# A change to a kernel

A Trainium2 kernel in raw Bass. Each change is traced through the code before it is run; then its result is given, and at the end why.

## The inputs

From the reference program:

~~~python
D_MODEL = 1024
BATCH = 1
SEQ = 256
DEPTH = 1
HEAD_DIM = 64
DIL_PAIRS = ((128, 1), (512, 4), (2048, 16))
DIL_HEADS_PER_GROUP = 4
DIL_HEADS = DIL_HEADS_PER_GROUP * len(DIL_PAIRS)
DIL_WIDTH = DIL_HEADS * HEAD_DIM
DIL_OUT_WIDTH = DIL_HEADS_PER_GROUP * HEAD_DIM
SWA_WINDOW = 128
SWA_Q_HEADS = 8
SWA_KV_HEADS = 2
SWA_Q_WIDTH = SWA_Q_HEADS * HEAD_DIM
SWA_KV_WIDTH = SWA_KV_HEADS * HEAD_DIM
ROPE_THETA = 500000.0
ROPE_DIM = HEAD_DIM // 4
D_FF = 4 * D_MODEL
BLOCK = 128
EPS = 1e-6
NEG = -1e30
IN_SIZES = (DIL_WIDTH, DIL_WIDTH, DIL_WIDTH, SWA_Q_WIDTH, SWA_KV_WIDTH, SWA_KV_WIDTH, D_MODEL, D_MODEL)
IN_WIDTH = sum(IN_SIZES)
DEPTH_2 = 2
MIX_WIDTH = D_MODEL
DIFF_WIDTH = MIX_WIDTH // 2
DIFF_HEADS = DIFF_WIDTH // (2 * HEAD_DIM)
SWA_WIDTH = MIX_WIDTH - DIFF_WIDTH
SWA_Q_HEADS_2 = SWA_WIDTH // HEAD_DIM
SWA_GROUP = SWA_Q_HEADS_2 // SWA_KV_HEADS
WINDOW = 128
D_FF_2 = ((8 * D_MODEL // 3 + 127) // 128) * 128
ROPE_THETA_2 = 10000.0
LN_EPS = 1e-5
def setup_inputs(seed=0):
    out = dict(first_inputs(seed))
    for name, value in second_inputs(seed + 1).items():
        if name != "x":
            out[name + "_2"] = value
    return out
def setup_inputs(seed=0):
    import zlib
    import numpy as np
    out = dict(_drawn_inputs(seed))
    spreads = {}
    factors = {'ln1_g': 8.0,
     'q_norm_a': 8.0,
     'k_norm_a': 8.0,
     'q_norm_b': 8.0,
     'k_norm_b': 8.0,
     'sinks': 64.0,
     'ln2_g': 9.488,
     'diff_lambda_2': 2.891,
     'diff_subln_g_2': 8.0,
     'swa_sink_2': 64.0}
    for name, (base, spread) in spreads.items():
        noise = np.random.default_rng([zlib.crc32(name.encode()), seed]).standard_normal(out[name].shape)
        drawn = base * np.exp(spread * noise) if base else spread * noise
        out[name] = __import__('jax').numpy.asarray(drawn.astype(out[name].dtype))
    for name, factor in factors.items():
        out[name] = (out[name] * factor).astype(out[name].dtype)
    return out
~~~

## The kernel

This version passes the check below. Parts that the changes do not touch are left out, as marked.

~~~python
import math
from contextlib import ExitStack
import numpy as np
import concourse.bass as bass
from concourse import mybir
P = 128
TOK = 256
TT = TOK // P
DM = 1024
KD = DM // P
HD = 64
N1 = 5120
# ... lines 13 to 18 left out
DK2, DV2, SQ2, SK2, SV2 = 512, 1024, 1536, 2048, 2176
# ... lines 20 to 35 left out
BW = 512
# ... lines 37 to 45 left out
DIL_ORDER = (0, 2, 1)
# ... lines 47 to 50 left out
FFN_S = FF2 // FFN_H
# ... lines 52 to 56 left out
L_PROJ = 3 * FFN_S
L_WOUT = L_PROJ + P_ALL
L_FFN2 = L_WOUT + 4
L_UNITS = L_FFN2 + 3 * FFN_S
U_ALL = U_LAYER + LAYERS * L_UNITS
UNITS = 16
XT1 = 4
QK1_TILES, QK2_TILES = 17, 13
QK1_BANKS, QK2_BANKS = 9, 7
HALF = UNITS // 2
# ... lines 67 to 73 stand in the diff
ATT_HI = {0: 6, 2: 7, 4: 8, 6: 9, 8: 10, 10: 11, 16: 12, 17: 13, 19: 14}
ATT_LO = {0: (6, 0), 1: (6, 1), 2: (7, 0), 3: (7, 1), 4: (8, 0), 5: (8, 1), 7: (9, 0), 8: (9, 1), 9: (10, 0), 10: (10, 1),
          16: (11, 0), 17: (11, 1), 18: (12, 0), 19: (12, 1), 20: (13, 0), 21: (13, 1), 24: (14, 0)}
ATT_ROPES = {0: (P_DQ, 0), 2: (P_DQ, 1), 4: (P_DK, 0), 6: (P_DK, 1)}
def mlp_up(s):
    return U_MLP + (4 * s - 2 if s else 0)
def mlp_down(s):
    return U_MLP + (4 * s + 4 if s < MLP_S - 1 else 4 * s + 2)
def up_index(g):
    return g - 1 if g < MLP_S else g - 2 - (g - MLP_S) // FFN_S
def hid_acts(g):
    return 2 * g if g < 2 else 2 * (g - MLP_S + 1)
def hid_turns(g):
    return 0 if g == 0 else 2 * (1 + (g - MLP_S) // FFN_S)
def ffn_up(s):
    return 3 * s - 1 if s else 0
def ffn_down(s):
    return 3 * s + 4 if s < FFN_S - 1 else 3 * s + 2
FIRST_RING, RING = (0, 1, 2, 3, 4), (2, 3, 5, 6, 0, 1)
SLOT_OF = [FIRST_RING[u % 5] if u < U_MLP else RING[(u - U_MLP) % 6] for u in range(U_ALL)]
def earlier(u):
    return max((v for v in range(u) if SLOT_OF[v] == SLOT_OF[u]), default=None)
# ... lines 96 to 105 left out
AX = mybir.AxisListType
def build(nc, x, positions, ln1_g, w_in, q_norm_a, k_norm_a, q_norm_b, k_norm_b, sinks, w_branch_a,
# ... lines 108 to 124 left out
    with ctx:
        def sb(name, shape, dt=F32, at=None):
            if at is None:
# ... lines 128 to 131 left out
        KB = 1024
# ... lines 133 to 152 left out
        rope = sb("rope", [P, 4, 8 * ROPE2], at=at_rope)
# ... lines 154 to 168 left out
        proj2 = sb("proj2", [P, TT, N2], at=at_att)
        qkt2 = sb("qkt2", [P, QK2_TILES, TOK], at=at_att + 18 * KB)
        ebuf2 = [sb(f"ebuf2_{j}", [P, 2, TOK + 8], at=at_att + 31 * KB + 2112 * j) for j in range(3)]
        ptb2 = [sb(f"ptb2_{j}", [P, 2 * TOK], at=at_att + (38 + 2 * j) * KB) for j in range(2)]
        maps = sb("maps", [P, HALF, TOK], at=at_ln)
        cos2 = sb("cos2", [P, 2, TT, HD], at=at_att + 42 * KB)
        sin2 = sb("sin2", [P, 2, TT, HD], at=at_att + 43 * KB)
        ot_hi = sb("ot_hi", [P, KD, TOK], F32R, at=at_ht)
        ot_lo = sb("ot_lo", [P, KD, TOK], F32R, at=at_spare)
        g_rows = sb("g_rows", [KD, P], at=at_att + 12 * KB)
        where = [little_at]
        def little(name, shape, dt=F32):
# ... lines 181 to 184 left out
        mask = little("mask", [P, 6, TOK], BF16)
        ident = little("ident", [P, P])
# ... lines 187 to 207 left out
        ntop = little("ntop", [P, 4, 2])
# ... lines 209 to 223 left out
        dss = little("dss", [P, TT * 4])
# ... lines 225 to 227 left out
        ps = ctx.enter_context(nc.psum_tensor("ps", [P, 8, BW], F32))
# ... lines 229 to 264 left out
        qk_out = sem("qk_out")
        s_ready = sem("s_ready")
        top_ready = sem("top_ready")
        e_ready = sem("e_ready")
        esink_ready = sem("esink_ready")
        pt_ready = sem("pt_ready")
        pt_out = sem("pt_out")
        o_ready = sem("o_ready")
        o_out = sem("o_out")
# ... lines 274 to 278 left out
        o_act = sem("o_act")
# ... lines 280 to 294 left out
        def load(sp, u, dst, src):
            if EARLIER[u] is not None:
                sp.wait_ge(used, EARLIER[u] + 1)
            sp.dma_start(dst, src).then_inc(loaded[SLOT_OF[u]], 32)
# ... lines 299 to 327 left out
        def load_ln(sp, n, l, j):
            if j == 1:
                sp.wait_ge(o_ready, UNITS * (l + 2))
# ... lines 331 to 412 left out
        def split_hi(act, u):
            j = SLOT_OF[u]
            act.wait_ge(loaded[j], 32 * TURN[u])
            if u < U_BRANCH:
                scaled_hi(act, u, range(4)).then_inc(hi_done, 1)
                return
            act.activation(whi[j][:, :], raw[j][:, :], ACT.Copy).then_inc(hi_done, 1)
        def split_lo(dve, u):
# ... lines 421 to 425 left out
            dve.tensor_tensor(wlo[j][:, :], raw[j][:, :], whi[j][:, :].bitcast(F32), ALU.subtract).then_inc(lo_done, 1)
# ... lines 427 to 456 left out
        def _(pool):
# ... lines 458 to 497 left out
            for l in range(LAYERS):
                q = 3 * l
                norm_pool(pool, q)
                for j in range(HALF):
                    pool.wait_ge(o_act, UNITS * l + HALF + j + 1)
# ... lines 503 to 516 left out
        def xt_act(act, n, tiles=KD, toks=range(TT), banks=XT_BANKS, halves=range(2)):
            for t in toks:
                for b in halves:
                    m = min(4, tiles - 4 * b)
                    act.wait_ge(xt_tr, 4 * n + 2 * t + b + 1)
                    act.activation(xt_hi[:, 4 * b:4 * b + m, t * P:(t + 1) * P], xt_bank(banks, t, b, m),
                                   ACT.Copy).then_inc(xt_hi_done, 1)
        def branch_a_act(act):
            act.wait_ge(xt_tr, 5)
            act.activation(oat_hi[:, :, :], ps[:, 7, :].rearrange("p (k n) -> p k n", k=2), ACT.Copy).then_inc(xt_hi_done, 1)
        def branch_b_act(act, t):
            act.wait_ge(xt_tr, 6 + 2 * t)
            act.activation(xt_hi[:, 2:6, t * P:(t + 1) * P], ps[:, 7, :].rearrange("p (k n) -> p k n", k=4),
                           ACT.Copy).then_inc(xt_hi_done, 1 + t)
        def paired(ap, heads):
            return ap.rearrange("p (g r d) -> p r g d", r=KV, d=HD)[:, heads // 4]
        def read_strip(act, done, parts, banks, func, scale):
            act.wait_ge(used, done)
            for t in range(TT):
                for col, width, dst in parts:
                    src, d = ps[:, banks[t], col:col + width], dst(t)
                    if len(d.shape) == 3:
                        src = src.rearrange("p (g d) -> p g d", d=HD)
                    m = act.activation(d, src, func, scale=scale[:, t:t + 1])
                m.then_inc(proj_out, 1)
        def read_proj1(act, s):
# ... lines 543 to 552 left out
            elif s == 2:
# ... lines 554 to 558 left out
            read_strip(act, 2 * s + 2, parts, (2 * (s % 2), 2 * (s % 2) + 1), ACT.Copy, lrs)
# ... lines 560 to 572 left out
        def read_qk(act, events):
            for e in events:
                m = min(2, QK1_TILES - 2 * e)
                act.wait_ge(qk_tr, e + 1)
                act.activation(qkt1[:, 2 * e:2 * e + m, :],
                               ps[:, qk_bank(e), 0:m * TOK].rearrange("p (k n) -> p k n", k=m),
                               ACT.Copy).then_inc(qk_out, 1)
        scores1 = ps[:, 2:4, :].rearrange("p b n -> p (b n)")
        turned1 = ps[:, 4:6, :].rearrange("p b n -> p (b n)")
        def unit1(u):
            return (u // TT, u % TT) if u < HALF else ((u - HALF) % 4, (u - HALF) // 4)
        def width_of(u):
            return (DIL_G if u < HALF else KV) * P * (unit1(u)[1] + 1)
        def exps(act, u):
            act.wait_ge(top_ready, u + 1)
            i, e = u % 4, ebuf1[u % 3]
            if u < HALF:
                w = width_of(u)
                act.activation(e[:, 0:w], e[:, 0:w], ACT.Exp, bias=ntop[:, i, 0:1],
                               accum_out=den[:, i, 0:1]).then_inc(e_ready, 1)
                return
            w = width_of(u) // KV
            for r in range(KV):
                o = act.activation(e[:, r * w:(r + 1) * w], e[:, r * w:(r + 1) * w], ACT.Exp,
                                   bias=ntop[:, i, r:r + 1], accum_out=den[:, i, r:r + 1])
            o.then_inc(e_ready, 1)
            g = unit1(u)[0]
            for r in range(KV):
                o = act.activation(esink[:, i, r:r + 1], sink1[:, g + 4 * r:g + 4 * r + 1], ACT.Exp,
                                   bias=ntop[:, i, r:r + 1])
            o.then_inc(esink_ready, 1)
        def read_pt(act, u):
            w = width_of(u)
            act.wait_ge(pt_ready, u + 1)
            if u >= 2:
                act.wait_ge(o_ready, u - 1)
            act.activation(ptb1[u % 2][:, 0:w], turned1[:, 0:w], ACT.Copy).then_inc(pt_out, 1)
        def window_unit(f):
            return f // TT, f % TT
# ... lines 612 to 619 stand in the diff
            for r in range(KV):
# ... lines 621 to 649 stand in the diff
                           ACT.Copy).then_inc(qk_out, 1)
        def read_window_v(act, l, t):
            act.wait_ge(rope_read, 8 * l + 3 + t)
            act.activation(proj2[:, t, SV2:SV2 + KV * HD], ps[:, 6 + t, KV * HD:2 * KV * HD], ACT.Copy).then_inc(v_read, 1)
        def read_diff_v(act, l, u, t):
            if t == 0:
                act.wait_ge(dv_tile, l + 1)
            else:
                act.wait_ge(used, u + L_PROJ + P_ALL)
            act.activation(proj2[:, t, DV2:DV2 + BW], ps[:, t, :], ACT.Copy).then_inc(v_read, 1)
        def heads_act(act, n, t):
            act.wait_ge(xt_tr, 4 * n + 2 * t + 2)
            act.activation(ot_hi[:, 0:4, t * P:(t + 1) * P], ps[:, 2 + t, :].rearrange("p (k n) -> p k n", k=4),
                           ACT.Copy).then_inc(xt_hi_done, 2)
        def head_square(act, i):
# ... lines 665 to 668 left out
            act.activation(square1[:, 0:heads * HD], proj1[:, i % 2, col:col + heads * HD], ACT.Square).then_inc(head_sq, 1)
        def rms_act(act, i, toks=range(TT)):
            for t in toks:
                if i > 0:
                    act.wait_ge(res_ready, t + 1)
                act.activation(normed[:, t, :], xres[:, t, :], ACT.Square,
                               accum_out=mv[:, t, 1:2]).then_inc(rms_sum, 1)
        def norm_act(act, q, t):
            act.wait_ge(mean_ready, 2 * q + t + 1)
            act.activation(squares[:, t, :], xres[:, t, :], ACT.Square, bias=nmean[:, t:t + 1],
                           accum_out=mv[:, t, 1:2]).then_inc(var_ready, 1)
# ... lines 680 to 684 left out
        def ht_act(act, g, ffn):
            k = (FFN_H if ffn else BW) // P
            for t in range(TT):
                act.wait_ge(hid_tr, hid_turns(g) + t + 1)
                act.activation(ht_hi[0][:, 0:k, t * P:(t + 1) * P],
                               ps[:, HID_BANKS[t], 0:k * P].rearrange("p (k n) -> p k n", k=k),
                               ACT.Copy).then_inc(ht_hi_done, 1)
# ... lines 692 to 694 left out
        def ffn_act(act, u, g, f, after):
            for j in range(2):
                split_hi(act, u + ffn_up(1) + j)
            act.activation(scratch[:, :], ident[:, 0:1], ACT.Silu)
            hidden_act(act, g, u + ffn_up(0) + 1, True)
            split_hi(act, u + ffn_down(0))
            ht_act(act, g, True)
            for s in range(1, FFN_S - 1):
                split_hi(act, u + ffn_up(s + 1))
                gate_act(act, g + s)
                split_hi(act, u + ffn_up(s + 1) + 1)
                split_hi(act, u + ffn_down(s))
                act.wait_ge(hid_ready, 2 * (g + s) + 2)
                act.activation(ht_hi[s % 2][:, 0:2, :], hidden2, ACT.Copy).then_inc(ht_hi_done, 2)
# ... lines 709 to 713 left out
            for k in range(2):
                act.wait_ge(hid_ready, 2 * (g + e) + k + 1)
                act.activation(ht_hi[e % 2][:, k, :], hidden2[:, k, :], ACT.Copy).then_inc(ht_hi_done, 1)
        @block.scalar
        def _(act):
# ... lines 719 to 747 left out
            for i in range(UNITS + 3):
# ... lines 749 to 762 left out
                if i in STEP_HI:
                    split_hi(act, STEP_HI[i])
            branch_b_act(act, 1)
            split_hi(act, U_WOUT1 + 1)
            xt_act(act, 2, toks=(0,))
            split_hi(act, U_WOUT1 + 2)
            xt_act(act, 2, toks=(1,))
            split_hi(act, U_WOUT1 + 3)
            split_hi(act, mlp_up(0))
            rms_act(act, 1, (0,))
            split_hi(act, mlp_up(0) + 1)
# ... lines 774 to 776 left out
            for j in range(2):
                split_hi(act, mlp_up(1) + j)
            hidden_act(act, 0, mlp_up(0) + 1, False)
            split_hi(act, mlp_down(0))
            ht_act(act, 0, False)
            split_hi(act, mlp_down(0) + 1)
            for s in range(1, MLP_S):
                for j in range(2):
                    if s < MLP_S - 1:
                        split_hi(act, mlp_up(s + 1) + j)
                    act.wait_ge(hid_ready, 2 * s + j + 1)
                    act.activation(ht_hi[s % 2][:, 2 * j:2 * j + 2, :], hidden4[:, 2 * j:2 * j + 2, :],
                                   ACT.Copy).then_inc(ht_hi_done, 1)
                for j in range(2):
                    split_hi(act, mlp_down(s) + j)
            for j in range(2):
                split_hi(act, U_LAYER + j)
            xt_act(act, XT1)
            for l in range(LAYERS):
                u, g, n = U_LAYER + L_UNITS * l, MLP_S + 2 * FFN_S * l, XT1 * (l + 1)
                ffn_act(act, u, g, 2 * l, (u + L_PROJ, u + L_PROJ + 1))
# ... lines 798 to 800 left out
                split_hi(act, u + L_PROJ + 2)
                xt_act(act, n + 1, toks=(1,))
                for v in (3, 4, 5):
                    split_hi(act, u + L_PROJ + v)
                act.activation(scratch[:, :], ident[:, 0:1], ACT.Exp)
                for e in range(2):
                    layer_read_qk(act, l, e, 2 + e, 8 + 2 * e, 2)
                for t in range(TT):
                    read_window_v(act, l, t)
                layer_read_qk(act, l, 2, 4, 12, 1)
                for i in range(STEPS):
                    if i == VALUES_0:
                        read_diff_v(act, l, u, 0)
                    if i == VALUES_1:
# ... lines 815 to 833 stand in the diff
                    norm_act(act, 3 * l + 1, t)
                    xt_act(act, n + 3, toks=(t,), banks=XT_BANKS_MIX)
                last = l == LAYERS - 1
                ffn_act(act, u + L_FFN2, g + FFN_S, 2 * l + 1, () if last else (u + L_UNITS, u + L_UNITS + 1))
                for t in range(TT):
                    norm_act(act, 3 * l + 2, t)
                    if not last:
                        xt_act(act, n + 4, toks=(t,))
        def branch_a_dve(dve):
            dve.wait_ge(xt_hi_done, 5)
            dve.tensor_tensor(oat_lo[:, :, :], ps[:, 7, :].rearrange("p (k n) -> p k n", k=2),
                              oat_hi[:, :, :].bitcast(F32), ALU.subtract).then_inc(xt_lo_done, 1)
        def branch_b_dve(dve, t):
            tok = slice(t * P, (t + 1) * P)
            dve.wait_ge(xt_hi_done, 6 + 2 * t)
            dve.tensor_tensor(xt_lo[:, 2:6, tok], ps[:, 7, :].rearrange("p (k n) -> p k n", k=4),
                              xt_hi[:, 2:6, tok].bitcast(F32), ALU.subtract).then_inc(xt_lo_done, 1 + t)
        def xt_dve(dve, n, tiles=KD, toks=range(TT), banks=XT_BANKS, halves=range(2)):
            for t in toks:
                for b in halves:
                    m = min(4, tiles - 4 * b)
                    ks, tok = slice(4 * b, 4 * b + m), slice(t * P, (t + 1) * P)
                    dve.wait_ge(xt_hi_done, 4 * n + 2 * t + b + 1)
                    dve.tensor_tensor(xt_lo[:, ks, tok], xt_bank(banks, t, b, m),
                                      xt_hi[:, ks, tok].bitcast(F32), ALU.subtract).then_inc(xt_lo_done, 1)
        def maxima(dve, u):
            if u >= 3:
                dve.wait_ge(pt_ready, u - 2)
            dve.wait_ge(s_ready, u + 1)
            i, e, s = u % 4, ebuf1[u % 3], scores1
            if u < HALF:
                w = width_of(u)
                n = w // DIL_G
                dve.tensor_tensor_reduce(e[:, 0:w].rearrange("p (g n) -> p g n", g=DIL_G),
                                         s[:, 0:DIL_G * TOK].rearrange("p (g n) -> p g n", g=DIL_G)[:, :, 0:n],
                                         mask[:, 0:DIL_G, TOK - n:TOK], SCALE, -3e38, ALU.add, ALU.max, top[:, i, 0:1])
                dve.drain()
                dve.tensor_scalar(ntop[:, i, 0:1], top[:, i, 0:1], -1.0, None, ALU.mult).then_inc(top_ready, 1)
# ... lines 872 to 874 left out
            for r in range(KV):
                dve.tensor_tensor_reduce(e[:, r * w:(r + 1) * w], s[:, r * BW:r * BW + w], mask[:, 3, TOK - w:TOK],
                                         SCALE, -3e38, ALU.add, ALU.max, top[:, i, r:r + 1])
            dve.drain()
            dve.scalar_tensor_tensor(ntop[:, i, :], top[:, i, :], -1.0, nsink[:, i, :], ALU.mult, ALU.min).then_inc(top_ready, 1)
        def reciprocals(dve, u):
            i = u % 4
            if u < HALF:
                dve.wait_ge(e_ready, u + 1)
                dve.reciprocal(rden[:, i, 0:1], den[:, i, 0:1])
                return
            dve.wait_ge(esink_ready, u - HALF + 1)
# ... lines 887 to 889 left out
        def read_out(dve, u):
            dve.wait_ge(o_ready, u + 1)
            o, (h, qt) = ps[:, 6, :], unit1(u)
            if u < HALF:
# ... lines 894 to 899 left out
            m.then_inc(o_out, 1)
        def rotate_out(dve, l, part, t, bank, ready):
            heads = 2 if part == P_SKV else 8
            col = {P_SQ: SQ2, P_SKV: SK2, P_DQ: 0, P_DK: DK2}[part]
            x = ps[:, bank, 0:heads * HD].rearrange("p (h d) -> p h d", d=HD)
            c, s = (z[:, 0 if part in (P_SQ, P_DQ) else 1, t:t + 1, :].to_broadcast([P, heads, HD]) for z in (cos2, sin2))
            t1, t2 = (rope[:, 2 * j:2 * j + 2, :].rearrange("p j n -> p (j n)")[:, 0:heads * HD] for j in range(2))
# ... lines 907 to 911 left out
            dst = proj2[:, t, col:col + heads * HD]
# ... lines 913 to 922 left out
        def rope_tables2(dve):
            for j, scale in enumerate((SCALE, 1.0)):
                for h in range(2):
                    cols = slice(h * ROPE2, (h + 1) * ROPE2)
                    dve.tensor_scalar(cos2[:, j, :, cols], cosb[:, :, ROPE1:ROPES], scale, None, ALU.mult)
                    dve.tensor_scalar(sin2[:, j, :, cols], sinb[:, :, ROPE1:ROPES], scale if h == 0 else -scale, None, ALU.mult)
            dve.tensor_scalar(neg_sink2[:, :, :], sink2[:, :, :], -1.0, None, ALU.mult)
        def layer_max(dve, l, f):
            b, i, e, s = UNITS * (l + 1), f % 4, ebuf2[f % 3], layer_set(f)
            if f >= 3:
                dve.wait_ge(pt_ready, b + f - 2)
# ... lines 934 to 949 stand in the diff
            dve.reciprocal(rden[:, i, :], den[:, i, :])
            dve.drain()
            if f < HALF:
                dve.tensor_scalar(e[:, 1, 0:TOK], e[:, 1, 0:TOK], rden[:, i, 1:2], None, ALU.mult)
                m = dve.tensor_scalar(e[:, 0, 0:TOK], e[:, 0, 0:TOK], rden[:, i, 0:1], None, ALU.mult)
            else:
                dve.tensor_scalar(e[:, 1, 0:TOK], e[:, 1, 0:TOK], rden[:, i, 1:2], lam[:, l:l + 1], ALU.mult, ALU.mult)
                dve.drain()
# ... lines 958 to 969 stand in the diff
            dve.scalar_tensor_tensor(proj2[:, t, h * 2 * HD:(h + 1) * 2 * HD], ps[:, out_bank(f), 0:P],
                                     drs[:, f - HALF:f - HALF + 1], subg[:, l, :], ALU.mult, ALU.mult).then_inc(o_out, 1)
            if h == 3:
                dve.drain().then_inc(xt_src, 2)
        def heads_dve(dve, n, t):
            tok = slice(t * P, (t + 1) * P)
            dve.wait_ge(xt_hi_done, 4 * n + 2 * t + 2)
            dve.tensor_tensor(ot_lo[:, 0:4, tok], ps[:, 2 + t, :].rearrange("p (k n) -> p k n", k=4),
                              ot_hi[:, 0:4, tok].bitcast(F32), ALU.subtract).then_inc(xt_lo_done, 2)
        def sum_squares(dve, i):
            heads = NORMS[i][0]
            dve.wait_ge(head_sq, i + 1)
            dve.tensor_reduce(ssum[:, 0:heads], square1[:, 0:heads * HD].rearrange("p (h d) -> p h d", d=HD),
                              AX.X, ALU.add).then_inc(head_ss, 1)
        def norm_heads(dve, i):
# ... lines 985 to 999 left out
            tmp = [rope[:, j, 0:heads * ROPE1].rearrange("p (h d) -> p h d", d=ROPE1) for j in range(4)]
            c, s = (z[:, t:t + 1, 0:ROPE1].to_broadcast([P, heads, ROPE1]) for z in (cosb, sinb))
            rotate(dve, v[:, :, 0:ROPE1], v[:, :, ROPE1:2 * ROPE1], c, s, *tmp).then_inc(roped, 1)
        def rms_dve(dve, i, toks=range(TT)):
            dve.wait_ge(g_loaded, 16)
            for t in toks:
                dve.wait_ge(rms_rstd, 2 * i + t + 1)
                for h in range(2):
                    cols = slice(h * BW, (h + 1) * BW)
# ... lines 1009 to 1016 left out
        def ht_dve(dve, g, ffn):
            k = (FFN_H if ffn else BW) // P
            for t in range(TT):
                tok = slice(t * P, (t + 1) * P)
                dve.wait_ge(ht_hi_done, 2 * g + t + 1)
                dve.tensor_tensor(ht_lo[0][:, 0:k, tok], ps[:, HID_BANKS[t], 0:k * P].rearrange("p (k n) -> p k n", k=k),
                                  ht_hi[0][:, 0:k, tok].bitcast(F32), ALU.subtract).then_inc(ht_lo_done, 1)
        def up_sum(dve, j, k, n):
            b = UP_BANKS[j] + k
            return dve.tensor_reduce(hid_a[:, j, k * TOK:(k + n) * TOK].rearrange("p (k n) -> p k n", k=n),
                                     ps[:, b:b + n, :].rearrange("p k (j n) -> p k n j", j=2), AX.X, ALU.add)
        def ht_rest(dve, g, par, k, n, src, done, by):
            dve.wait_ge(ht_hi_done, 2 * g + done)
            dve.tensor_tensor(ht_lo[par][:, k:k + n, :], src, ht_hi[par][:, k:k + n, :].bitcast(F32),
                              ALU.subtract).then_inc(ht_lo_done, by)
# ... lines 1032 to 1072 left out
        def norm_dve(dve, q, n, y, u, ffn, last=False):
            def add(t, h):
                xs, src = xres[:, t, h * BW:(h + 1) * BW], ps[:, 4 + 2 * t + h if ffn else 4 * h + t, :]
# ... lines 1076 to 1081 left out
                dve.scalar_tensor_tensor(xs, src, (0.5 if ffn else 1.0) / ALPHA, xs, ALU.mult, ALU.add,
                                         accum_out=sums[:, t, h:h + 1])
# ... lines 1084 to 1145 left out
        def lambdas_sums(dve):
            dve.tensor_tensor(dprod[:, :, :, :], dlam[:, :, 0:4:2, :], dlam[:, :, 1:4:2, :], ALU.mult)
            dve.drain()
            dve.tensor_reduce(dsum[:, :, :], dprod[:, :, :, :], AX.X, ALU.add).then_inc(lam_sum, 1)
# ... lines 1150 to 1157 left out
        def _(dve):
# ... lines 1159 to 1226 left out
            def add_branches(t, h, done):
                cols = slice(h * BW, (h + 1) * BW)
                if done is not None:
# ... lines 1230 to 1262 left out
            for t in range(TT):
                for h in range(2):
                    cols = slice(h * BW, (h + 1) * BW)
# ... lines 1266 to 1272 left out
            for l in range(LAYERS):
                u, g, n, q = U_LAYER + L_UNITS * l, MLP_S + 2 * FFN_S * l, XT1 * (l + 1), 3 * l
                y, last = 4 + 8 * l, l == LAYERS - 1
                ffn_dve(dve, u, g, (u + L_PROJ, u + L_PROJ + 1))
                norm_dve(dve, q, n + 1, y, u + L_PROJ - 1, True)
                split_lo(dve, u + L_PROJ + 2)
                rotate_out(dve, l, P_SQ, 0, 0, (rope_tile, 4 * l + 1))
                split_lo(dve, u + L_PROJ + 3)
                rotate_out(dve, l, P_SQ, 1, 1, (used, u + L_PROJ + P_SKV))
                split_lo(dve, u + L_PROJ + 4)
                rotate_out(dve, l, P_SKV, 0, 6, (rope_tile, 4 * l + 2))
                rotate_out(dve, l, P_SKV, 1, 7, (used, u + L_PROJ + P_DQ))
                split_lo(dve, u + L_PROJ + 5)
# ... lines 1286 to 1303 stand in the diff
                heads_dve(dve, n + 2, 1)
                norm_dve(dve, q + 1, n + 3, y + 3, u + L_FFN2 - 1, False)
                ffn_dve(dve, u + L_FFN2, g + FFN_S, () if last else (u + L_UNITS, u + L_UNITS + 1))
                norm_dve(dve, q + 2, n + 4, y + 5, u + L_UNITS - 1, True, last)
        def block_of(w, u, b, width=BW):
            return w[SLOT_OF[u]][:, b * width:(b + 1) * width]
        def tile_mm(pe, hi, lo, k, u, b, t, bank, start, stop, width=BW):
            o, tok = ps[:, bank, 0:width], slice(t * P, (t + 1) * P)
            pe.matmul(o, hi[:, k, tok], block_of(whi, u, b, width), start=start, stop=False)
            pe.matmul(o, hi[:, k, tok], block_of(wlo, u, b, width), start=False, stop=False)
            return pe.matmul(o, lo[:, k, tok], block_of(whi, u, b, width), start=False, stop=stop)
# ... lines 1315 to 1323 left out
        def strip(pe, u, banks, width=BW, between=None, at=2):
            for k in range(KD):
                strip_block(pe, u, k, banks, width)
                if between is not None and k == at:
# ... lines 1328 to 1330 left out
        def xt_half_pe(pe, n, t, b, src, tiles=KD, banks=XT_BANKS):
# ... lines 1332 to 1335 left out
            for i, k in enumerate(range(4 * b, min(4 * b + 4, tiles))):
                m = pe.transpose(ps[:, banks[2 * t + b], i * P:(i + 1) * P], src[:, t, k * P:(k + 1) * P], ident[:, :])
            m.then_inc(xt_tr, 1)
        def first_tile(pe, n, u, t, bank, before_last=None):
            o, tok = ps[:, bank, :], slice(t * P, (t + 1) * P)
            for k in range(KD):
# ... lines 1342 to 1345 left out
                pe.matmul(o, xt_hi[:, k, tok], block_of(whi, u + k // 4, k % 4), start=k == 0, stop=False)
                pe.matmul(o, xt_hi[:, k, tok], block_of(wlo, u + k // 4, k % 4), start=False, stop=False)
            for k in range(KD):
                if k % 4 == 0:
                    pe.wait_ge(xt_lo_done, 4 * n + 2 * t + k // 4 + 1)
                if k == 4 and before_last is not None:
                    before_last()
                m = pe.matmul(o, xt_lo[:, k, tok], block_of(whi, u + k // 4, k % 4), start=False, stop=k == KD - 1)
# ... lines 1354 to 1356 left out
        def pairs_of_first_tile(pe, q, what):
            o, tok, u = ps[:, 0, :], slice(0, P), q // 2
            if what == "hi hi":
                pe.wait_ge(hi_done if q % 2 else half_hi, u + 1)
                pe.wait_ge(xt_hi_done, u + 1)
            elif what == "lo hi":
# ... lines 1363 to 1386 left out
        def first_strip(pe, n, src, u, turned=1, banks=XT_BANKS, tile=None):
# ... lines 1388 to 1406 left out
        def qk_pe(pe, e):
            if e == 6:
                pe.wait_ge(roped, 4)
            before = e - 4 if e < 6 else e - 1
            if before >= 0:
                pe.wait_ge(qk_out, before + 1)
# ... lines 1413 to 1420 left out
        def scores(pe, u):
            if u in (0, HALF):
                pe.wait_ge(qk_out, 6 if u == 0 else QK1_BANKS)
            if u >= 1:
                pe.wait_ge(top_ready, u)
# ... lines 1426 to 1431 left out
            for i, (r, qtile, ktile) in enumerate(parts):
                rows = slice(r * HD, (r + 1) * HD)
                c = DIL_ORDER.index(i) * TOK if u < HALF else i * BW
                m = pe.matmul(s[:, c:c + n], qkt1[rows, qtile, qt * P:(qt + 1) * P], qkt1[rows, ktile, 0:n],
                              start=True, stop=True)
            m.then_inc(s_ready, 1)
        def turn_probs(pe, u):
            pe.wait_ge(e_ready, u + 1)
            if u >= 1:
                pe.wait_ge(pt_out, u)
            for j in range(width_of(u) // P):
                m = pe.transpose(turned1[:, j * P:(j + 1) * P], ebuf1[u % 3][:, j * P:(j + 1) * P], ident[:, :])
            m.then_inc(pt_ready, 1)
        def outputs(pe, u):
            pe.wait_ge(pt_out, u + 1)
            if u >= 1:
                pe.wait_ge(o_out, u)
            o, pt, (h, qt) = ps[:, 6, :], ptb1[u % 2], unit1(u)
            nk = qt + 1
            if u < HALF:
                rows = [(o[:, 0:HD], [(DIL_ORDER.index(g) * nk + k, proj1[:, k, V1 + (4 * g + h) * HD:V1 + (4 * g + h + 1) * HD])
                                      for g in range(DIL_G) for k in range(nk)])]
            else:
                rows = [(o[:, r * HD:(r + 1) * HD],
                         [(r * nk + k, proj1[:, k, VB1 + r * HD:VB1 + (r + 1) * HD]) for k in range(nk)]) for r in range(KV)]
            for dst, terms in rows:
                for i, (j, v) in enumerate(terms):
                    m = pe.matmul(dst, pt[:, j * P:(j + 1) * P], v, start=i == 0, stop=i == len(terms) - 1)
            m.then_inc(o_ready, 1)
# ... lines 1461 to 1471 left out
        def branch_a_piece(pe, p):
# ... lines 1473 to 1477 left out
            if p == 4:
                pe.wait_ge(top_ready, UNITS)
# ... lines 1480 to 1482 left out
        def turn_branch_a(pe):
            pe.wait_ge(o_out, HALF)
            pe.wait_ge(qk_out, QK1_BANKS)
            for k in range(2):
                for t in range(TT):
                    m = pe.transpose(ps[:, 7, (2 * k + t) * P:(2 * k + t + 1) * P], proj1[:, t, k * P:(k + 1) * P], ident[:, :])
            m.then_inc(xt_tr, 1)
        def turn_branch_b(pe, t):
            pe.wait_ge(o_out, HALF + 4 * (t + 1))
            pe.wait_ge(xt_lo_done, 5 + t)
            for k in range(4):
# ... lines 1494 to 1520 stand in the diff
                g, t = window_unit(f)
                q, k = 8 + g, 12
            else:
                q, t = diff_unit(f)
# ... lines 1525 to 1549 stand in the diff
                else:
                    pe.wait_ge(e_ready, UNITS * (l + 2) - 1)
            else:
                pe.wait_ge(o_out, UNITS * (l + 1) + before + 1)
            if f == HALF:
                pe.wait_ge(v_read, 4 * l + 4)
            pt = ptb2[f % 2] if f < HALF else maps[:, f - HALF, :]
            for k in range(TT):
# ... lines 1558 to 1564 stand in the diff
                    m = pe.matmul(ps[:, out_bank(f), 0:P], pt[:, k * P:(k + 1) * P], proj2[:, k, DV2 + h * 2 * HD:DV2 + (h + 1) * 2 * HD],
                                  start=k == 0, stop=k == TT - 1)
            m.then_inc(o_ready, 1)
        def strip_piece(pe, l, u, p):
            part = p // 16
            t, k = (p % 16) // 8, p % 8
            if part == 3:
                wout_piece(pe, l, u + L_WOUT + t, t, 4, k // 4, k % 4, True)
                return
            v = u + L_PROJ + (P_DQ, P_DK, P_DV)[part]
# ... lines 1575 to 1583 left out
        def wout_piece(pe, l, v, h, k0, t, k, start):
            if k0 == 4 and t == k == 0:
                pe.wait_ge(o_out, UNITS * (l + 1) + HALF)
                if h == 1:
                    pe.wait_ge(e_ready, UNITS * (l + 2))
# ... lines 1589 to 1592 left out
            m = tile_mm(pe, ot_hi, ot_lo, k0 + k, v, k, t, 4 * h + t, start and k == 0, not start and k == 3)
# ... lines 1594 to 1596 left out
        def heads_pe(pe, n, t, l):
            pe.wait_ge(xt_src, 4 * n + 2 * t + 2)
            pe.wait_ge(e_ready, UNITS * (l + 2) - 1)
            for k in range(4):
                m = pe.transpose(ps[:, 2 + t, k * P:(k + 1) * P], proj2[:, t, k * P:(k + 1) * P], ident[:, :])
            m.then_inc(xt_tr, 2)
        def hid_tile_pe(pe, g, t, ffn):
            pe.wait_ge(hid_ready, 2 * g + t + 1)
            for k in range((FFN_H if ffn else BW) // P):
                m = pe.transpose(ps[:, HID_BANKS[t], k * P:(k + 1) * P], hid_b[:, t, k * P:(k + 1) * P], ident[:, :])
            m.then_inc(hid_tr, 1)
        def up_unit(pe, u, j, tiles):
            o, w = lambda k: ps[:, UP_BANKS[j] + k, :], SLOT_OF[u]
            block = lambda b, k: slice(b * BW // 2 + k * P, b * BW // 2 + (k + 1) * P)
# ... lines 1611 to 1616 left out
            for k in tiles:
                for b in range(KD):
                    m = pe.matmul(o(k)[:, 0:TOK], wlo[w][:, block(b, k)], xt_hi[:, b, :], start=False, stop=b == KD - 1)
            return m
        def up_chunk(pe, u, g, first=None, tile=False):
            for j in range(2):
                if first is not None and j == 1:
# ... lines 1624 to 1644 left out
        def ffn_pe(pe, u, g, f, n, late=None, banks=XT_BANKS):
# ... lines 1646 to 1652 left out
            before, end = u + ffn_down(e - 1), u + ffn_down(e)
            pe.wait_ge(lo_done, before + 1)
# ... lines 1655 to 1671 left out
        def _(pe):
# ... lines 1673 to 1676 left out
            pe.transpose(ps[:, 0, 0:KD], g_rows[:, :], ident[0:KD, 0:KD]).then_inc(g_turned, 1)
# ... lines 1678 to 1754 left out
            for l in range(LAYERS):
                u, g, n = U_LAYER + L_UNITS * l, MLP_S + 2 * FFN_S * l, XT1 * (l + 1)
                ffn_pe(pe, u, g, 2 * l, n, lambda: xt_half_pe(pe, n + 1, 0, 0, xres))
                first_strip(pe, n + 1, xres, u + L_PROJ, tile=rope_tile)
                v = u + L_PROJ + P_SKV
# ... lines 1760 to 1764 left out
                p = 0
                while p < FILL_BEFORE:
                    if p == 2:
                        layer_turn_qk(pe, l, "sq", 8, 4, SQ2, 2)
                    if p == 6:
                        layer_turn_qk(pe, l, "sk", 12, 1, SK2, 4)
# ... lines 1771 to 1779 stand in the diff
                    if i == TURN_DQ:
                        layer_turn_qk(pe, l, "dq", 0, 4, 0, 6)
                    if i == TURN_DK:
                        layer_turn_qk(pe, l, "dk", 4, 4, DK2, 8)
                    for _ in range(n_fill):
                        strip_piece(pe, l, u, p)
                        p += 1
                    if i == HEADS_0:
# ... lines 1788 to 1806 left out
def kernel(**inputs):
# ... lines 1808 to 1815 left out
    args.append(nc.dram_tensor("out_0_dram", (1, TOK, DM), F32, kind="ExternalOutput").ap())
# ... lines 1817 to 1819 left out
~~~

## The check

Each version is built for the chip and then run in the instruction-level simulator with its race detector on. The run must end, and the outputs must be finite and agree with the reference within bounds. A version can fail by a data race, a semaphore race, a deadlock, NaN or inf, wrong values, a read of memory that it has not written, or a refusal by the build. The simulator fills memory that was never written with NaN and refuses most reads of bytes that still belong to an earlier tile.

## Change 1, to the kernel above

~~~diff
--- before.py
+++ after.py
@@ -67,7 +67,6 @@
 XT_BANKS, XT_BANKS_MIX = (4, 5, 6, 7), (6, 7, 2, 3)
 UP_BANKS = (2, 0)
 HID_BANKS = (4, 5)
-SET_TURNS = ("sq", "sk", 0, 1, 2, 3, "dq", 4, 5, 6, 7, "dk", 8, 9, 10, 11, 12, 13, 14, 15)
 FILL_BEFORE, FILL = 8, (4,) * 6 + (2,) * 14 + (1, 1, 2)
 STEPS = len(FILL)
 TURN_DQ, TURN_DK, VALUES_0, VALUES_1, FIRST_OUT, HEADS_0 = 3, 7, 10, 14, 15, 20
@@ -612,8 +611,12 @@
         def diff_unit(f):
             return (f - HALF) % 4, (f - HALF) // 4
         def layer_set(f):
-            b = 2 + 2 * (SET_TURNS.index(f) % 2)
-            return ps[:, b:b + 2, :]
+            if f < HALF:
+                return ps[:, 2:4, f % 2 * TOK:(f % 2 + 1) * TOK]
+            b = 2 + 2 * (f % 2)
+            return ps[:, b:b + 2, 0:TOK]
+        def turned2(f):
+            return ps[:, 5 + f % 2, :] if f < HALF else ps[:, 6, 0:TOK]
         def layer_exps(act, l, f):
             act.wait_ge(top_ready, UNITS * (l + 1) + f + 1)
             i, e = f % 4, ebuf2[f % 3]
@@ -621,29 +624,28 @@
                 if f < HALF:
                     n, src = TOK + 1, e[:, r, 0:TOK + 1]
                 else:
-                    n, src = TOK, layer_set(f)[:, r, 0:TOK]
+                    n, src = TOK, layer_set(f)[:, r, :]
                 m = act.activation(e[:, r, 0:n], src, ACT.Exp, bias=ntop[:, i, r:r + 1], accum_out=den[:, i, r:r + 1])
             m.then_inc(e_ready, 1)
         def layer_read_pt(act, l, f):
             act.wait_ge(pt_ready, UNITS * (l + 1) + f + 1)
             if f < HALF:
-                act.activation(ptb2[f % 2][:, :], ps[:, 6, :], ACT.Copy).then_inc(pt_out, 1)
+                act.activation(ptb2[f % 2][:, :], turned2(f), ACT.Copy).then_inc(pt_out, 1)
             else:
-                act.activation(maps[:, f - HALF, :], ps[:, 6, 0:TOK], ACT.Copy).then_inc(pt_out, 1)
+                act.activation(maps[:, f - HALF, :], turned2(f), ACT.Copy).then_inc(pt_out, 1)
         def out_bank(f):
             return 7 if f < HALF else (7, 3, 2, 6, 7, 3, 6, 7)[f - HALF]
         def out_of_step(i):
-            if 3 <= i < HALF + 3:
-                return i - 3
             return HALF + i - FIRST_OUT if i >= FIRST_OUT else None
+        def window_outs(i):
+            return i - 4 if i % 2 == 0 and 4 <= i < HALF + 4 else None
+        def window_out_act(act, l, f):
+            act.wait_ge(o_ready, UNITS * (l + 1) + f + 2)
+            act.activation(ot_hi[:, 4 + f // 2, :], ps[:, 7, 0:TOK], ACT.Copy).then_inc(o_act, 2)
         def layer_out_act(act, l, f):
             act.wait_ge(o_ready, UNITS * (l + 1) + f + 1)
-            if f < HALF:
-                g, t = window_unit(f)
-                m = act.activation(ot_hi[:, 4 + g, t * P:(t + 1) * P], ps[:, 7, 0:P], ACT.Copy)
-            else:
-                m = act.activation(rope[:, f % 4, 0:2 * HD], ps[:, out_bank(f), 0:P], ACT.Square, accum_out=dss[:, f - HALF:f - HALF + 1])
-            m.then_inc(o_act, 1)
+            act.activation(rope[:, f % 4, 0:2 * HD], ps[:, out_bank(f), 0:P], ACT.Square,
+                           accum_out=dss[:, f - HALF:f - HALF + 1]).then_inc(o_act, 1)
         def layer_read_qk(act, l, e, bank, tile, m):
             act.wait_ge(qk_tr, QK1_BANKS + QK2_BANKS * l + e + 1)
             act.activation(qkt2[:, tile:tile + m, :], ps[:, bank, 0:m * TOK].rearrange("p (k n) -> p k n", k=m),
@@ -815,19 +817,21 @@
                         read_diff_v(act, l, u, 1)
                     if i == HEADS_0 + 1:
                         heads_act(act, n + 2, 0)
+                    if i < HALF and i in ATT_HI:
+                        split_hi(act, u + L_PROJ + ATT_HI[i])
+                    if window_outs(i) is not None:
+                        window_out_act(act, l, window_outs(i))
                     if 0 <= i - 2 < UNITS:
                         layer_read_pt(act, l, i - 2)
                     if out_of_step(i) is not None:
                         layer_out_act(act, l, out_of_step(i))
-                    if i == TURN_DQ + 1:
-                        for e in range(2):
-                            layer_read_qk(act, l, 3 + e, 2 + 2 * (SET_TURNS.index("dq") % 2) + e, 2 * e, 2)
-                    if i == TURN_DK:
-                        for e in range(2):
-                            layer_read_qk(act, l, 5 + e, 2 + 2 * (SET_TURNS.index("dk") % 2) + e, 4 + 2 * e, 2)
                     if i < UNITS:
                         layer_exps(act, l, i)
-                    if i in ATT_HI:
+                    if i in (TURN_DQ, TURN_DK):
+                        e = 3 if i == TURN_DQ else 5
+                        for j in range(2):
+                            layer_read_qk(act, l, e + j, 4 + j, 2 * (e + j - 3), 2)
+                    if i >= HALF and i in ATT_HI:
                         split_hi(act, u + L_PROJ + ATT_HI[i])
                 heads_act(act, n + 2, 1)
                 for t in range(TT):
@@ -934,16 +938,16 @@
             if f < HALF:
                 g, t = window_unit(f)
                 dve.tensor_copy(e[:, :, TOK:TOK + 1], sink2[:, l, g:8:4].unsqueeze(2))
-                dve.wait_ge(s_ready, b + f + 1)
+                dve.wait_ge(s_ready, b + f - f % 2 + 2)
                 for r in range(KV):
-                    dve.tensor_tensor_reduce(e[:, r, 0:TOK], s[:, r, 0:TOK], mask[:, 4 + t, :],
+                    dve.tensor_tensor_reduce(e[:, r, 0:TOK], s[:, r, :], mask[:, 4 + t, :],
                                              1.0, -3e38, ALU.add, ALU.max, top[:, i, r:r + 1])
                 dve.drain()
                 dve.scalar_tensor_tensor(ntop[:, i, :], top[:, i, :], -1.0, neg_sink2[:, l, g:8:4],
                                          ALU.mult, ALU.min).then_inc(top_ready, 1)
                 return
             dve.wait_ge(s_ready, b + f + 1)
-            dve.tensor_reduce(ntop[:, i, :], s[:, :, 0:TOK], AX.X, ALU.max, negate=True).then_inc(top_ready, 1)
+            dve.tensor_reduce(ntop[:, i, :], s, AX.X, ALU.max, negate=True).then_inc(top_ready, 1)
         def layer_probs(dve, l, f):
             i, e = f % 4, ebuf2[f % 3]
             dve.wait_ge(e_ready, UNITS * (l + 1) + f + 1)
@@ -958,12 +962,10 @@
                 m = dve.scalar_tensor_tensor(e[:, 0, 0:TOK], e[:, 0, 0:TOK], rden[:, i, 0:1], e[:, 1, 0:TOK],
                                              ALU.mult, ALU.subtract)
             m.then_inc(a_ready, 1)
-        def layer_out_dve(dve, l, f):
-            dve.wait_ge(o_act, UNITS * l + f + 1)
-            g, t = window_unit(f)
-            tok = slice(t * P, (t + 1) * P)
-            dve.tensor_tensor(ot_lo[:, 4 + g, tok], ps[:, 7, 0:P], ot_hi[:, 4 + g, tok].bitcast(F32),
-                              ALU.subtract).then_inc(o_out, 1)
+        def window_out_dve(dve, l, f):
+            dve.wait_ge(o_act, UNITS * l + f + 2)
+            dve.tensor_tensor(ot_lo[:, 4 + f // 2, :], ps[:, 7, 0:TOK], ot_hi[:, 4 + f // 2, :].bitcast(F32),
+                              ALU.subtract).then_inc(o_out, 2)
         def sub_norm(dve, l, f):
             h, t = diff_unit(f)
             dve.wait_ge(drs_ready, HALF * l + f - HALF + 1)
@@ -1286,18 +1288,24 @@
                 for i in range(STEPS + 2):
                     if i == HEADS_0 + 1:
                         heads_dve(dve, n + 2, 0)
-                    if i < UNITS:
-                        layer_max(dve, l, i)
-                    if 0 <= i - 1 < UNITS:
-                        layer_probs(dve, l, i - 1)
-                    if 3 <= i < HALF + 3:
-                        layer_out_dve(dve, l, i - 3)
-                    if FIRST_OUT < i <= STEPS:
-                        sub_norm(dve, l, out_of_step(i - 1))
                     if i in ATT_ROPES:
                         part, t = ATT_ROPES[i]
                         rotate_out(dve, l, part, t, t, (rope_tile, 4 * l + (3 if part == P_DQ else 4)) if t == 0 else
                                    (used, u + L_PROJ + part + 2))
+                    if i < HALF and i % 2 == 0:
+                        layer_max(dve, l, i)
+                        layer_max(dve, l, i + 1)
+                    elif HALF <= i < UNITS:
+                        layer_max(dve, l, i)
+                    if window_outs(i) is not None:
+                        window_out_dve(dve, l, window_outs(i))
+                    if i < HALF and i % 2 == 0:
+                        layer_probs(dve, l, i)
+                        layer_probs(dve, l, i + 1)
+                    elif HALF < i <= UNITS:
+                        layer_probs(dve, l, i - 1)
+                    if FIRST_OUT < i <= STEPS:
+                        sub_norm(dve, l, out_of_step(i - 1))
                     if i in ATT_LO:
                         split_lo_half(dve, u + L_PROJ + ATT_LO[i][0], ATT_LO[i][1])
                 split_lo_half(dve, u + L_FFN2 + 1, 1)
@@ -1494,27 +1502,31 @@
                 m = pe.transpose(ps[:, 7, k * P:(k + 1) * P], proj1[:, t, OA_W + k * P:OA_W + (k + 1) * P], ident[:, :])
             m.then_inc(xt_tr, 1 + t)
         def layer_turn_qk(pe, l, what, tile, tiles, col, heads):
-            turn = SET_TURNS.index(what)
             pe.wait_ge(roped, 4 + 8 * l + heads)
-            if turn >= 2:
-                pe.wait_ge(top_ready, UNITS * (l + 1) + SET_TURNS[turn - 2] + 1)
+            if what == "dq":
+                pe.wait_ge(qk_out, QK1_BANKS + QK2_BANKS * l + 3)
+                pe.wait_ge(pt_out, UNITS * (l + 1) + 1)
+            elif what == "dk":
+                pe.wait_ge(qk_out, QK1_BANKS + QK2_BANKS * l + 5)
+                pe.wait_ge(pt_out, UNITS * (l + 1) + 5)
             for i in range(tiles):
-                bank, c = 2 + 2 * (turn % 2) + i // 2, 2 * (i % 2)
+                bank, c = (2 if what == "sq" else 4) + i // 2, 2 * (i % 2)
                 for t in range(TT):
                     m = pe.transpose(ps[:, bank, (c + t) * P:(c + t + 1) * P],
                                      proj2[:, t, col + i * P:col + (i + 1) * P], ident[:, :])
                 if i % 2 == 1 or i == tiles - 1:
                     m.then_inc(qk_tr, 1)
         def layer_scores(pe, l, f):
-            b, qk, before = UNITS * (l + 1), QK1_BANKS + QK2_BANKS * l, SET_TURNS[SET_TURNS.index(f) - 2]
-            if f in (0, 1):
+            b, qk = UNITS * (l + 1), QK1_BANKS + QK2_BANKS * l
+            if f == 0:
                 pe.wait_ge(qk_out, qk + 3)
-            elif before == "dq":
-                pe.wait_ge(qk_out, qk + 5)
-            elif before == "dk":
-                pe.wait_ge(qk_out, qk + 7)
+            elif f <= HALF:
+                if f % 2 == 0:
+                    pe.wait_ge(top_ready, b + f)
+            elif f == HALF + 1:
+                pe.wait_ge(pt_out, b + HALF - 1)
             else:
-                pe.wait_ge(e_ready if before >= HALF else top_ready, b + before + 1)
+                pe.wait_ge(e_ready, b + f - 1)
             if f == HALF:
                 pe.wait_ge(qk_out, qk + 7)
             if f < HALF:
@@ -1525,25 +1537,32 @@
                 k = 4 + q
             for r in range(KV):
                 rows = slice(r * HD, (r + 1) * HD)
-                m = pe.matmul(layer_set(f)[:, r, 0:TOK], qkt2[rows, q, t * P:(t + 1) * P], qkt2[rows, k, :],
+                m = pe.matmul(layer_set(f)[:, r, :], qkt2[rows, q, t * P:(t + 1) * P], qkt2[rows, k, :],
                               start=True, stop=True)
             m.then_inc(s_ready, 1)
         def layer_turn_probs(pe, l, f):
             pe.wait_ge(a_ready, UNITS * l + f + 1)
-            if f == 0:
+            if f == 1:
                 pe.wait_ge(v_read, 4 * l + 1)
-            else:
-                pe.wait_ge(pt_out, UNITS * (l + 1) + f)
+            elif f >= 2:
+                pe.wait_ge(pt_out, UNITS * (l + 1) + (f - 1 if f < HALF else f))
+            if f == 2:
+                pe.wait_ge(qk_out, QK1_BANKS + QK2_BANKS * l + 5)
+            if f == 6:
+                pe.wait_ge(qk_out, QK1_BANKS + QK2_BANKS * l + 7)
             for r in range(KV if f < HALF else 1):
                 for k in range(TT):
                     c = (r * TT + k) * P
-                    m = pe.transpose(ps[:, 6, c:c + P], ebuf2[f % 3][:, r, k * P:(k + 1) * P], ident[:, :])
+                    m = pe.transpose(turned2(f)[:, c:c + P], ebuf2[f % 3][:, r, k * P:(k + 1) * P], ident[:, :])
             m.then_inc(pt_ready, 1)
         def layer_outputs(pe, l, f):
             pe.wait_ge(pt_out, UNITS * (l + 1) + f + 1)
             before = max((d for d in range(f) if out_bank(d) == out_bank(f)), default=None)
             if f == 0:
                 pe.wait_ge(v_read, 4 * l + 2)
+            elif f < HALF:
+                if f % 2 == 0:
+                    pe.wait_ge(o_out, UNITS * (l + 1) + f)
             elif before is None:
                 if out_bank(f) == 6:
                     pe.wait_ge(pt_out, UNITS * (l + 2))
@@ -1558,7 +1577,7 @@
                 if f < HALF:
                     for r in range(KV):
                         c = (r * TT + k) * P
-                        m = pe.matmul(ps[r * HD:(r + 1) * HD, 7, 0:P], proj2[:, k, SV2 + r * HD:SV2 + (r + 1) * HD],
+                        m = pe.matmul(ps[r * HD:(r + 1) * HD, 7, f % 2 * P:(f % 2 + 1) * P], proj2[:, k, SV2 + r * HD:SV2 + (r + 1) * HD],
                                       pt[:, c:c + P], start=k == 0, stop=k == TT - 1)
                 else:
                     h = diff_unit(f)[0]
@@ -1771,9 +1790,18 @@
                     strip_piece(pe, l, u, p)
                     p += 1
                 for i, n_fill in enumerate(FILL):
-                    if i < UNITS:
+                    if i < HALF and i % 2 == 0:
                         layer_scores(pe, l, i)
-                    if 0 <= i - 2 < UNITS:
+                        layer_scores(pe, l, i + 1)
+                    elif HALF <= i < UNITS:
+                        layer_scores(pe, l, i)
+                    if window_outs(i) is not None:
+                        layer_outputs(pe, l, window_outs(i))
+                        layer_outputs(pe, l, window_outs(i) + 1)
+                    if i % 2 == 0 and 2 <= i <= HALF:
+                        layer_turn_probs(pe, l, i - 2)
+                        layer_turn_probs(pe, l, i - 1)
+                    elif HALF < i - 1 <= UNITS:
                         layer_turn_probs(pe, l, i - 2)
                     if out_of_step(i) is not None:
                         layer_outputs(pe, l, out_of_step(i))
~~~

### Trace

**Step 1. The hunks.**
- `SET_TURNS` is removed.
- `layer_set`: window units f<8 share banks 2:4, columns by f%2; diff units alternate banks 2:4 and 4:6. New `turned2`: bank 5+f%2 for windows, bank 6 otherwise.
- `layer_exps` and `layer_read_pt` use these views. New `window_outs` and `window_out_act` (bank 7, `o_act` +2).
- Scalar loop reordered; dq and dk are read from banks 4 and 5.
- `layer_max` waits on `s_ready` for the pair.
- `window_out_dve` replaces `layer_out_dve` (`o_out` +2).
- Vector loop: ropes first, then max(i), max(i+1), window out, probs(i), probs(i+1) at even i<8.
- `layer_turn_qk` and `layer_scores`: new banks and waits.
- `layer_turn_probs` and `layer_outputs`: new waits, bank 7 columns by f%2.
- Tensor loop issues units in pairs.

**Step 2. Counts.** HALF=8, UNITS=16, l=0, so b=16 and qk=9. `window_outs` gives 0, 2, 4, 6 at i=4, 6, 8, 10. `o_act` gains 4×2=8 before the diff units, which fits the pool's `UNITS * l + HALF + j + 1`. `o_out` also gains 8. Turns on the tensor engine: (0,1) at i=2, (2,3) at 4, (4,5) at 6, (6,7) at 8, then 8 at i=10 through 15 at i=17. All sixteen are issued in order.

**Step 3. Order per engine.**
- Tensor: i=0 scores 0, 1. i=2 scores 2, 3, turn 0, 1. i=3 dq. i=4 scores 4, 5, outputs 0, 1, turn 2, 3.
- Vector: i=0 rope, max 0, max 1, probs 0, probs 1. i=2 rope, max 2, max 3, probs 2, probs 3. i=4 rope, max 4, max 5, window out 0, probs 4, probs 5.
- Scalar: i=0 split_hi, exps 0. i=1 exps 1. i=2 split_hi, read_pt 0, exps 2. i=3 read_pt 1, exps 3, read_qk dq.

**Step 4. Step i=0.** max 0 waits `s_ready` ≥ 16+0−0+2=18, met by scores 0 and 1 after `qk_out` ≥ 12. max 1 waits 16+1−1+2=18 too. They raise `top_ready` to 17 and 18. exps 0 and 1 raise `e_ready` to 17 and 18. probs 0 and 1 raise `a_ready` to 1 and 2. This trip completes.

**Step 5. Does `ebuf2` suffice for pairs?** It has three buffers, `ebuf2[f % 3]`. max 3 writes buffer 0, which turn 0 reads. The retained guard is `if f >= 3: dve.wait_ge(pt_ready, b + f - 2)`.
- i=2: scores 2 waits `top_ready` ≥ 18, met. `s_ready` reaches 20. max 2 writes buffer 2 unguarded, its first use in this loop. max 3 waits `pt_ready` ≥ 17, which turn 0 gives after `a_ready` ≥ 1. Met.
- i=4: scores 4 waits `top_ready` ≥ 20, given by max 3. max 4 waits `pt_ready` ≥ 18 (turn 1, i=2). max 5 waits ≥ 19, which is turn 2. On the tensor queue turn 2 stands behind outputs 0 and 1. Those wait `pt_out` ≥ 17 and 18 (scalar i=2, 3) and `v_read` ≥ 2, with no `o_out` wait for f=0 or 1. Turn 2 waits `a_ready` ≥ 3, `pt_out` ≥ 17 and `qk_out` ≥ 14 (scalar i=3). None depends on max 5, so no cycle forms here.

**Step 6. i=6: is there a cycle through `o_out`?** max 7 waits `pt_ready` ≥ 21 (turn 4, tensor i=6). Ahead of it, outputs 2 waits `o_out` ≥ 18, raised by window out 0 at vector i=4, after max 5. That waits `o_act` ≥ 2, from scalar i=4, which waits `o_ready` ≥ 18 (outputs 1). Met. probs 4 then needs exps 4, which follows read_pt 2 (`pt_ready` ≥ 19, turn 2). Met. Turn 4 waits `a_ready` ≥ 5 and `pt_out` ≥ 19. The chain moves forward.

**Step 7. dq and dk against the ropes.** dq at tensor i=3 waits `roped` ≥ 10, vector rope at i=2, now ahead of max 2. That rope waits `used` ≥ u+L_PROJ+P_DQ+2. With FILL_BEFORE=8 and four pieces a step, pieces 8–11 go at i=0 and 12–15 at i=1, so the 16 dq pieces end at i=1, before scores 2. dk: pieces 16–19 at i=2, 20–23 at i=3; t=0 ends at i=3, before the rope at vector i=4. Pieces 24–31 end at i=5, before the rope at i=6. Lines 1575–1583, which raise `rope_tile` and `used`, are left out. The scalar `split_hi` moved to the head of steps 0–6 waits on `loaded`, whose load waits on `used` of an earlier slot owner; P_ALL and the P_ constants are left out.

**Step 8. Bank 5.** Turn 0 writes it with no wait beyond `a_ready`; sk uses bank 4 only (tiles=1). dq writes banks 4 and 5 after `qk_out` ≥ 12 and `pt_out` ≥ 17 (read_pt 0). Turn 2 waits `qk_out` ≥ 14. Turn 4 waits `pt_out` ≥ 19 (read_pt 2). dk waits `pt_out` ≥ 21 (read_pt 4) and `qk_out` ≥ 14. Turn 6 waits `qk_out` ≥ 16 and `pt_out` ≥ 21. scores 9 writes banks 4:6 after `pt_out` ≥ 23 (read_pt 6), which follows the dk reads on the scalar queue and behind scores 8's `qk_out` ≥ 16. Every reuse has its wait.

**Step 9. Bank 6.** Turn 1 waits `v_read` ≥ 1, the read of bank 6; that read waited on `rope_read`. Turns 3, 5, 7 wait `pt_out` ≥ 18, 20, 22 (read_pt 1, 3, 5). Turn 8 waits ≥ 24 (read_pt 7). Ordered.

**Step 10. Banks 2 and 3.** Both units of a pair are written before either is read, by the `s_ready` wait of +2. scores 2, 4, 6, 8 wait `top_ready` ≥ b+f, the last max of the previous pair. Odd units carry no wait and follow the even unit; the Trainium skill (TensorE: Matmul & The Clock Gate) states that matmuls start and end in program order. The second `start=True` clears bits only, and each matmul is a one-instruction group, so the first unit's data stays. scores 10 waits `e_ready` ≥ 25 (exps 8).

**Step 11. Bank 7.** outputs f and f+1 use columns 0:128 and 128:256. Group f closes at k=1 before group f+1 opens. Within a unit, r=0 and r=1 write partitions 0–63 and 64–127, different quadrants. The scalar read waits `o_ready` ≥ b+f+2, the vector read `o_act` ≥ f+2, the next pair `o_out` ≥ b+f. Columns map t=0,1 to tokens 0:256 of `ot_hi[:, 4 + f // 2, :]`, g=f//2. outputs 8 has before=7 and waits `o_out` ≥ 24, the total after window out 6.

**Step 12. `ptb2`.** read_pt 2 (scalar i=4) overwrites `ptb2[0]`, which outputs 0 reads. It follows `window_out_act` 0 with `o_ready` ≥ 18, and waits `pt_ready` ≥ 19 from turn 2, issued after outputs 0 and 1. read_pt 3, 4, 6 repeat this pattern with thresholds 20, 21, 23.

**Step 13. i=8 to 10.** max 8 waits `pt_ready` ≥ 22 (turn 5, i=6). outputs 4 waits `o_out` ≥ 20 (vector i=6). Turns 6 and 7 need probs 6 and 7 (vector i=6). max 9 waits ≥ 23 (turn 6); scores 9 needs read_pt 6 at scalar i=8, behind window out 4. max 10 waits ≥ 24 (turn 7). probs 8 runs at vector i=9, ahead of turn 8. Every pair increment by 2 comes from one instruction, and waits land on even totals or later single increments.

**Step 14. Weighing.** No cycle, unguarded bank reuse or wrong index appears in the printed lines. The residual risks lie in the early `split_hi` and the ropes, whose feeding lines are left out. The riskiest new access is dq and dk sharing bank 5 with the even turns, closed by `pe.wait_ge(pt_out, UNITS * (l + 1) + 1)`, its +5 twin, and the `qk_out` waits at f==2 and f==6. The version is expected to pass.

Verdict before the run: it passes the check (chance of passing: 77 in 100).

### Result

The version passed the check. It also gave the right result on a Trainium2 chip.

## Why change 1 passed

A near version failed with a data race:

~~~text
PsumBankConflict: PSUM bank conflict (core 0): DVE READ(ps) and the earlier PE WRITE(ps) both use PSUM bank 2, partitions 0-31, and nothing orders them: the earlier instruction is PE instruction #2930 and engine DVE is only synchronized with PE instructions through #2929.
Prior Instruction I-7630 :  PE Matmult out=[dt.float32@ps_set+1280:[[4096, 128], [1, 256]]] in=[dt.float32@qkt2_96_set+3072:[[3328, 64], [1, 256]], dt.float32@qkt2_96_set+2176:[[3328, 64], [1, 128]]] start_tensor_calc=True stop_tensor_calc=True tile_size=(64, 128) tile_position=(0, 0) 
[cut]
~~~

From that version to this one (the hunks that bear on the fault; 11 others are left out):

~~~diff
--- before.py
+++ after.py
@@ -616,9 +612,10 @@
             return (f - HALF) % 4, (f - HALF) // 4
         def layer_set(f):
-            b = SCORE_BANKS[f // 2]
-            return ps[:, b:b + 2, f % 2 * TOK:(f % 2 + 1) * TOK]
+            if f < HALF:
+                return ps[:, 2:4, f % 2 * TOK:(f % 2 + 1) * TOK]
+            b = 2 + 2 * (f % 2)
+            return ps[:, b:b + 2, 0:TOK]
         def turned2(f):
-            bank, c = TURNED_AT[f]
-            return ps[:, bank, c * P:c * P + (2 * TOK if f < HALF else TOK)]
+            return ps[:, 5 + f % 2, :] if f < HALF else ps[:, 6, 0:TOK]
         def layer_exps(act, l, f):
             act.wait_ge(top_ready, UNITS * (l + 1) + f + 1)
@@ -943,5 +939,5 @@
                 g, t = window_unit(f)
                 dve.tensor_copy(e[:, :, TOK:TOK + 1], sink2[:, l, g:8:4].unsqueeze(2))
-                dve.wait_ge(s_ready, b + f + 1)
+                dve.wait_ge(s_ready, b + f - f % 2 + 2)
                 for r in range(KV):
                     dve.tensor_tensor_reduce(e[:, r, 0:TOK], s[:, r, :], mask[:, 4 + t, :],
@@ -1788,14 +1791,18 @@
                     p += 1
                 for i, n_fill in enumerate(FILL):
-                    if i % 2 == 0:
-                        for f in range(i, min(i + 2, UNITS)):
-                            layer_scores(pe, l, f)
-                        for f in range(max(i - 5, 0), min(i - 3, HALF)):
-                            layer_outputs(pe, l, f)
-                        for f in range(max(i - 3, 0), min(i - 1, UNITS - 1)):
-                            layer_turn_probs(pe, l, f)
-                    if i == UNITS + 1:
-                        layer_turn_probs(pe, l, UNITS - 1)
-                    if i >= FIRST_OUT:
+                    if i < HALF and i % 2 == 0:
+                        layer_scores(pe, l, i)
+                        layer_scores(pe, l, i + 1)
+                    elif HALF <= i < UNITS:
+                        layer_scores(pe, l, i)
+                    if window_outs(i) is not None:
+                        layer_outputs(pe, l, window_outs(i))
+                        layer_outputs(pe, l, window_outs(i) + 1)
+                    if i % 2 == 0 and 2 <= i <= HALF:
+                        layer_turn_probs(pe, l, i - 2)
+                        layer_turn_probs(pe, l, i - 1)
+                    elif HALF < i - 1 <= UNITS:
+                        layer_turn_probs(pe, l, i - 2)
+                    if out_of_step(i) is not None:
                         layer_outputs(pe, l, out_of_step(i))
                     if i == TURN_DQ:
~~~

The most fragile place is banks 2 and 3. `layer_set` now puts window units f and f+1 into the two column halves of the same banks, and the tensor loop issues both `layer_scores` back to back.

The deciding rule comes from the Trainium skill (PSUM — Partial Sum Buffer): two engines on one bank and quadrant collide even on disjoint columns. The message applies the same rule.

The guard is `dve.wait_ge(s_ready, b + f - f % 2 + 2)`. For l=0 both units of the first pair wait for 18, which the last matmul of unit 1 raises.

The near version kept `b + f + 1`, which is 17 for f=0. Its prior instruction I-7630 writes `ps_set+1280`: 1024+256, bank 2, second half. Its operands are `qkt2` +3072 (tile 12) and +2176 (tile 8, t=1), on 64 partitions. That is r=0 of unit 1's scores. The vector engine was synchronized only through #2929, so #2930 stayed unordered. The near tensor loop issues units 0 and 1 back to back, so #2929 is the last matmul of unit 0, the one that satisfies `b + f + 1` for f=0. The reader's own line is cut from the message; the vector read of bank 2 behind that wait is the reduce in `layer_max` for f=0.

In the kernel before the change, `b + f + 1` held because `SET_TURNS` gave units 0 and 1 different bank pairs. It still holds for the diff units, where `2 + 2 * (f % 2)` alternates the banks.

The trace in hindsight. Step 10 decided it: it tied the shared banks 2 and 3 to the pair wait on `s_ready`, counted as 18 in step 4.

Step 14 ranked bank 5 as the riskiest access; the near run shows the banks 2 and 3 wait to be a line whose loss fails the check. Step 7 rested on left-out lines (`rope_tile`, `used`, the P_ constants). Step 8 cleared turn 0 against sk alone; the earlier users of bank 5 through `XT_BANKS` went unchecked. The counts covered l=0 only. The pass settles these doubts for the check, and the chip run gave the right result.

To carry over. When a change packs two matmul outputs into column halves of one PSUM bank, on the same partitions, and issues them back to back, check that the reader of the first half is ordered after the last matmul into that bank (here by a wait on a later matmul's increment), not only after its own half.
